# A change to a kernel

A Trainium2 kernel in raw Bass. Each change is traced through the code before it is run; then its result is given, and at the end why.

## The inputs

From the reference program:

~~~python
D_MODEL = 1024
BATCH = 1
SEQ = 256
DEPTH = 2
D_MIX = D_MODEL
GLA_HEADS = 4
GLA_DK = 64
GLA_DV = 128
GLA_QK = GLA_HEADS * GLA_DK
GLA_WIDTH = GLA_HEADS * GLA_DV
GLA_LOWRANK = 16
GLA_TAU = 16.0
GLA_CHUNK = 64
SSD_HEADS = 8
SSD_HEADDIM = 64
SSD_WIDTH = SSD_HEADS * SSD_HEADDIM
SSD_GROUPS = 2
SSD_STATE = 64
SSD_BC = SSD_GROUPS * SSD_STATE
SSD_CONV = 4
SSD_CONV_DIM = SSD_WIDTH + 2 * SSD_BC
SSD_CHUNK = 128
D_FF = 3584
N_EXPERTS = 8
TOP_K = 2
EPS = 1e-6
IN_SIZES = (GLA_QK, GLA_QK, GLA_WIDTH, GLA_WIDTH, GLA_LOWRANK,
            SSD_WIDTH, SSD_WIDTH, SSD_BC, SSD_BC, SSD_HEADS)
IN_SPLITS = [int(s) for s in np.cumsum(IN_SIZES)[:-1]]
D_IN_PROJ = int(sum(IN_SIZES))
DEPTH_2 = 1
GRID_W = 64
CTX_LEN = 256
N_MOD = 6
D_HY = 512
HY_ORDER = 2
HY_BANDS = 16
HY_EMB = 1 + 2 * HY_BANDS
HY_FFN = 64
HY_DECAY_TARGET = 1e-2
HY_FAST_PCT = 0.3
HY_SLOW_PCT = 1.5
NA_HEADS = 8
HEAD_DIM = 64
D_NA = NA_HEADS * HEAD_DIM
WIN_ROWS = 8
WIN_COLS = 16
ROPE_THETA = 10000.0
def setup_inputs(seed=0):
    out = dict(first_inputs(seed))
    for name, value in second_inputs(seed + 1).items():
        if name != "x":
            out[name + "_2"] = value
    return out
def setup_inputs(seed=0):
    import zlib
    import numpy as np
    out = dict(_drawn_inputs(seed))
    spreads = {}
    factors = {'gla_norm_w': 3.875,
     'conv_b': 3.036,
     'ssd_norm_w': 3.441,
     'norm1_g_2': 3.35,
     'b_in_2': 2.815,
     'hy_conv_b_2': 3.485,
     'hy_f1_b_2': 4.127,
     'hy_f2_b_2': 3.364,
     'hy_f3_b_2': 3.024,
     'hy_sin_freq_2': 6.095,
     'q_norm_g_2': 8.0,
     'k_norm_g_2': 22.097,
     'na_rpb_2': 64.0,
     'norm2_g_2': 8.0,
     'peer_u_2': 2.783}
    for name, (base, spread) in spreads.items():
        noise = np.random.default_rng([zlib.crc32(name.encode()), seed]).standard_normal(out[name].shape)
        drawn = base * np.exp(spread * noise) if base else spread * noise
        out[name] = jnp.asarray(drawn.astype(out[name].dtype))
    for name, factor in factors.items():
        out[name] = (out[name] * factor).astype(out[name].dtype)
    return out
~~~

## The kernel

This version passes the check below. Parts that the changes do not touch are left out, as marked.

~~~python
import math
from collections import deque
from contextlib import ExitStack
from itertools import chain
import numpy as np
import concourse.bass as bass
from concourse import mybir
ALU = mybir.AluOpType
ACT = mybir.ActivationFunctionType
AX = mybir.AxisListType
F32 = mybir.dt.float32
U32 = mybir.dt.uint32
# ... lines 13 to 39 left out
MS, NMS = layout([("gla", 128), ("ssd", 128), ("col", 256)])
HC, NHC = layout([("C", 512), ("S", 512), ("CI", 512), ("SI", 512), ("dec", 1024), ("ropeC", 256),
                  ("ropeS", 256), ("feats", 256)])
class Views:
    pass
class Tally:
    def __getattr__(self, name):
        return self
    def __call__(self, *args, **kw):
        return self
    def __enter__(self):
        return self
    def __exit__(self, *args):
        return False
class Count:
    def __init__(self, sems):
        self.sems, self.at, self.counting = sems, {}, True
        self.restart()
    def restart(self):
        self.n = dict.fromkeys(self.sems, 0)
        self.stage(next(iter(self.sems)))
    def stage(self, name):
        self.name, self.sem = name, self.sems[name]
    def mark(self, inst, name=None):
        inst.then_inc(self.sem, 1)
        self.n[self.name] += 1
        if name is not None:
            self.at[name] = self.now
        return inst
    @property
    def now(self):
        return (self.sem, self.n[self.name])
    def __getitem__(self, name):
        return self.at.get(name, (self.sem, 1)) if self.counting else self.at[name]
class Psum:
    def __init__(self, banks):
        self.banks, self.emptied = banks, {}
        self.restart()
    def restart(self):
        self.n, self.held, self.bank, self.before = {}, {}, {}, {}
    def place(self, name, among=range(8)):
        n = self.n.get(among, 0)
        i, self.n[among] = among[n % len(among)], n + 1
        self.before[name], self.held[i], self.bank[name] = self.held.get(i), name, self.banks[i]
        return self.banks[i]
    def free(self, name):
        return self.emptied.get(self.before[name])
class Ring:
    def __init__(self, bufs, halves, sems):
        self.bufs, self.halves, self.sems = bufs, halves, sems
        self.emptied, self.loaded, self.buf, self.slot, self.half = {}, {}, {}, {}, {}
        self.restart()
    def restart(self):
        self.n, self.order, self.held, self.before = 0, list(range(len(self.bufs))), {}, {}
        self.bytes = [0] * len(self.halves)
    def take(self, name, s, halves):
        self.bytes[halves[0]] += 16
        self.before[name] = list(dict.fromkeys(self.held[h] for h in halves if h in self.held))
        for h in halves:
            self.held[h] = name
        self.loaded[name] = (self.sems[halves[0]], self.bytes[halves[0]])
        return self.sems[halves[0]]
    def place(self, name):
        s = self.order[self.n // 2 % len(self.order)]
        self.n += 2
        self.buf[name], self.slot[name] = self.bufs[s], s
        return self.bufs[s], self.take(name, s, (2 * s, 2 * s + 1))
    def place_half(self, name):
        s = self.order[self.n // 2 % len(self.order)]
        h = 2 * s + self.n % 2
        self.n += 1
        self.buf[name], self.half[name] = self.halves[h], h
        return self.halves[h], self.take(name, s, (h,))
    def free(self, name):
        return [self.emptied[x] for x in self.before[name] if x in self.emptied]
STAGES = ("ada", "norm0", "mix0", "ffn0", "norm1", "mix1", "moe", "moe2", "second", "peer")
# ... lines 116 to 121 stand in the diff
    joins = {24: (NOWN + 2, NOWN + 3), 58: (NOWN + 4, NOWN + 5), 92: (NOWN + 6, NOWN + 7),
             96: (NOWN + 8, NOWN + 9)}
    for i in range(256):
        turn.extendleft(joins.get(i, ()))
        b = turn.popleft()
        turn.append(b)
        out.append((b, had.get(b)))
        had[b] = i
    return out
ROWS = row_places()
NROWS = NOWN + 10
QUARTERS = {r: (h, n) for h, rows in ((2, range(4)), (3, range(5, 12, 2)), *((h, range(16 * h - 48, 16 * h - 35, 4))
                                                                            for h in range(4, 8)))
            for n, r in enumerate(rows)}
QUERIED = {r + 2: h for r, (h, n) in QUARTERS.items() if n == 3}
SCORED = {r + 2: h for r, h in QUERIED.items()}
NDIAG = 8
def program(nc, T):
    with ExitStack() as ctx:
        def sb(name, n, dt=F32):
            return ctx.enter_context(nc.sbuf_tensor(name, [128, n], dt))[:, :]
        def sem(name):
            return ctx.enter_context(nc.semaphore(name))
        P = Count({s: sem(f"pe_{s}") for s in STAGES})
        V = Count({s: sem(f"dve_{s}") for s in STAGES})
        A = Count({s: sem(f"act_{s}") for s in STAGES})
        G = Count({s: sem(f"pool_{s}") for s in STAGES})
        pv = sb("pv", NPV)
        cs = sb("cs", NCS)
        ms = sb("ms", NMS, U32)
        xT = sb("xT", 2048).rearrange("p (k t) -> p k t", k=8)
        mods = sb("mods", 4 * 48)
        small = sb("small", 32)
        accb = sb("accb", 1024)
        selb = sb("sel", 1024)
        with ExitStack() as stage:
            hflat = stage.enter_context(nc.sbuf_tensor("h", [128, 2048], F32))[:, :]
            slots = [stage.enter_context(nc.sbuf_tensor(f"ring{i}", [128, SLOT], F32))[:, :] for i in range(NSLOT)]
            arena = stage.enter_context(nc.sbuf_tensor("arena", [128, ARENA], F32))[:, :]
        hflat_r = sb("h_r", 2048, F32R)
        slots_r = [sb(f"ring_r{i}", SLOT, F32R) for i in range(NSLOT)]
        arena_r = sb("arena_r", ARENA, F32R)
        hT = hflat.rearrange("p (k t) -> p k t", k=8)
        hc = arena[:, ARENA - NHC:ARENA]
        ring = Ring(slots, [s[:, c:c + 2048] for s in slots for c in (0, 2048)],
                    [sem(f"ring{i}_{h}_loaded") for i in range(NSLOT) for h in range(2)])
        ring_low = [s[:, c:c + 2048] for s in slots_r for c in (0, 2048)]
        psum = ctx.enter_context(nc.psum_tensor("ps", [128, 4096], F32))[:, :]
        ps = Psum([psum[:, 512 * i:512 * i + 512] for i in range(8)])
        in_pv, in_x, in_ones, in_cs, in_wide, in_sel, in_ms = [(sem(f"{n}_loaded"), 16) for n in
                                                      ("pv", "x", "ones", "cs", "wide", "sel", "ms")]
        row_sems = [sem(f"rows{i}_gathered") for i in range(NROWS)]
        in_c, in_c2, in_c2_again = [(sem(f"{n}_loaded"), 16 * k) for n, k in (("c", 1), ("c2", 2), ("c2_again", 1))]
        in_ctx, in_hc = (sem("ctx_loaded"), 16), (sem("hc_loaded"), 16)
        out_stored = (sem("out_stored"), 64)
        def pvc(name, i=0, n=1, rows=128):
            o = PV[name][0] + i
            return pv[0:rows, o:o + n]
        def cst(name, rows=128, cols=None):
            o, n = CS[name]
            return cs[0:rows, o:o + (cols or n)]
        def hcc(name, rows=128):
            o, n = HC[name]
            return hc[0:rows, o:o + n]
        def msk(name, n):
            return ms[:, MS[name][0]:MS[name][0] + n]
        def v4(x, k):
            return x.rearrange("p (k t) -> p k t", k=k)
        class Arena:
            def __init__(self, limit=ARENA):
                self.at, self.limit = 0, limit
            def __call__(self, n):
                a, self.at = self.at, self.at + n
                assert self.at <= self.limit, (self.at, self.limit)
                return arena[:, a:a + n]
# ... lines 197 to 201 left out
        class Ada:
            def __init__(self, name, w, n, s, ready, bias, outs, waste):
                self.name, self.w, self.n, self.s, self.ready = (name, n), w[n], n, s, ready
# ... lines 205 to 292 left out
        def second_memory():
# ... lines 294 to 314 left out
            m.yre, m.yim = v4(fb_[:, 0:1024], 2), v4(fb_[:, 1024:2048], 2)
            m.filt, m.gate = filt, v4(filt, 16)
            m.hy = [m.rn, m.tmp, hab, hcc("dec")[:, 0:512]]
# ... lines 318 to 493 left out
        def pe(e):
            def bank(name, among=range(8)):
                b = ps.place(name, among)
                if ps.free(name):
                    e.wait_ge(*ps.free(name))
                return b
# ... lines 500 to 518 left out
            def proj(tile, c0, nch, rhs, name, among=range(8), pairs=None):
                for m0 in range(0, nch, 2):
                    b = bank((*name, m0 // 2), among)
                    for j in range(2):
                        c = c0 + 128 * (m0 + j)
# ... lines 524 to 529 left out
            def norm_sum(name, p, among=HALF):
                if p == 0:
                    bank(name, among)
# ... lines 533 to 539 left out
            def norm_sums(name, among=HALF):
                bank(name, among)
                for k in (0, 1, 6, 7):
                    if k == 0:
                        e.wait_ge(*G[name, "added"])
                    elif k == 6:
# ... lines 546 to 572 left out
            def mixer(l):
# ... lines 574 to 578 left out
                P.mark(summed_as(b[0:16, 0:256], [(tile[:, k, 264:280], hT[:, k, :]) for k in range(8)],
                                 ("hT", "norm1", l)), ("alr", l))
                b = bank(("dt", l))
                P.mark(summed(b[0:8, 0:256], [(tile[:, k, 256:264], hT[:, k, :]) for k in range(8)]), ("dt", l))
                proj(tile, 0, 2, hT, ("bc", l))
# ... lines 584 to 592 left out
                proj(cols_of(("w_in", l, "xs")), 0, 4, hT, ("xs", l))
                done(("w_in", l, "xs"))
                arrived(("w_in", l, "qk"))
                proj(cols_of(("w_in", l, "qk")), 0, 4, hT, ("qk", l))
# ... lines 597 to 624 left out
                for t in range(2):
                    b = bank(("val", l, t))
                    P.mark(summed(b, [(hT[:, k, 128 * t:128 * t + 128], tile[:, k, :]) for k in range(8)]),
# ... lines 628 to 652 left out
                proj(cols_of(("w_in", l, "z")), 0, 4, hT, ("z", l))
# ... lines 654 to 673 left out
                for p in range(2):
                    b = bank(("g", l, p))
                    for j in range(2):
                        c = 128 * (2 * p + j)
                        last = summed(half(b, j), [(tile[:, k, c:c + 128], hT[:, k, :]) for k in range(8)])
# ... lines 679 to 785 left out
            def route():
# ... lines 787 to 789 left out
                for t in range(2):
                    last = summed_as(b[:, 8 * t:8 * t + 8],
                                     [(hT[:, k, 128 * t:128 * t + 128], m.rw[:, k, :]) for k in range(8)],
                                     ("hT", "norm2", 1))
                P.mark(last, "router")
                for t in range(2):
                    for q in range(2):
                        b = bank(("htm", t, q))
                        P.mark(turned(b, [hT[:, 4 * q + k, 128 * t:128 * t + 128] for k in range(4)]),
# ... lines 799 to 804 left out
            def experts(turn):
# ... lines 806 to 844 left out
                                last = three(ps.banks[3 + n], acts, (high[:, j, c], low[:, j, c]),
                                             f == 0 and h == 0 and j == 0, f == 6 and h == 1 and j == 1)
                        P.mark(last, ("md", turn, i, h))
                        done(("md", turn, i, h))
                def combine(x, pairs):
                    e.wait_ge(*A["ysb", turn, x])
                    e.wait_ge(*V["pw", turn, x])
                    for p in pairs:
                        b = bank(("mout", turn, x, p), WORK)
                        for j in range(2):
                            c = 128 * (2 * p + j)
                            last = e.matmul(half(b, j), m.ysb[:, c:c + 128], m.pw[x % 2], start=True, stop=True)
                        P.mark(last, ("mout", turn, x, p))
                prepare(0)
                for i in range(56):
                    x, f = divmod(i, 7)
                    if f == 0:
                        e.wait_ge(*V["xg low", turn, x])
                    first("mg", i)
                    if f == 1 and x:
                        combine(x - 1, (0, 1, 2))
                    first("mu", i)
                    if f == 1 and x:
                        combine(x - 1, (3,))
                    if i:
                        down(i - 1)
                    b = bank(("mt", turn, i), (2,))
                    e.wait_ge(*V["mact", turn, i])
                    P.mark(turned(b, [m.acts[i % 2][:, 128 * j:128 * j + 128] for j in range(4)]), ("mt", turn, i))
                    if f == 4 and x < 7:
                        prepare(x + 1)
                if turn == 0:
                    e.wait_ge(*V["flag"])
                    over.append(e.value_load(m.over, min_val=0, max_val=1))
                down(55)
                combine(7, (0, 1, 2, 3))
            for l in range(2):
                P.stage(f"norm{l}")
                mixer(l)
                if l == 0:
                    dense_ffn()
            over = []
            route()
            experts(0)
            P.at["moe done"] = P.now
            P.stage("moe2")
            with e.If(over.pop()):
                e.wait_ge(*V["moe done"])
                e.wait_ge(*A["moe done"])
                experts(1)
            with e.Else():
                e.wait_ge(*P["moe done"])
                e.sem_inc(P.sem, P.n["moe2"])
            P.stage("second")
            squares, factors = sq_of["final"]
            b = bank("final")
            e.wait_ge(*V["wsq"])
            for p in range(4):
                e.wait_ge(*A["final", "squares", p])
                for k in (2 * p, 2 * p + 1):
                    for t in range(2):
                        last = e.matmul(b[:, 2 * t:2 * t + 2], squares[:, k, 128 * t:128 * t + 128], wsq[:, k, :],
                                        start=(k == t == 0), stop=(k == 7), skip_group_check=True)
            P.mark(last, "final")
            m = se2
            b = bank("norm_x")
            for n, name in enumerate(("final", "norm_x")):
                e.wait_ge(*V["rstd", name])
                for t in range(2):
                    last = e.matmul(b[:, 256 * n + 128 * t:256 * n + 128 * t + 128],
                                    scr_end[:, 2048 + 2 * n + t:2049 + 2 * n + t].to_broadcast([128, 128]), ident,
                                    start=True, stop=True)
            P.mark(last, "factors")
            P.at["norm done"] = P.now
            def fill(n=1):
# ... lines 920 to 930 stand in the diff
                    if j:
                        P.mark(last, ("p2", c0, i))
                        if i == n - 1:
                            done(("w_in2", c0))
                    yield
            def piece_tm(i, rhs, ready):
                if i == 0:
                    arrived(("w_in2", 2560))
                tile = cols_of(("w_in2", 2560))
                b = bank(("p2", 2560, i))
                e.wait_ge(*A[ready, 7])
                t = i % 2
                P.mark(summed(b, [(rhs[:, k, 128 * t:128 * t + 128], tile[:, k, :]) for k in range(8)]
                              + [(ones[0:1, :], pvc("bv", 0, 512, rows=1))]), ("p2", 2560, i))
                if i == 3:
                    done(("w_in2", 2560))
                yield
            def branch(name, src, n, p):
                if p == 0:
                    arrived((name, n))
                tile = rows_of((name, n), 4, 512)
                b = bank((name, n, p))
                for j in range(2):
                    c = 128 * (2 * p + j)
                    last = summed(half(b, j), [(tile[:, k, c:c + 128], src[:, k, :]) for k in range(4)])
                    if j:
                        P.mark(last, (name, n, p))
                        if p:
                            done((name, n))
                    yield
            pieces = [piece(c0, i, 2, hT, "hT x") for c0 in (0, 512, 1024, 1536) for i in range(2)]
            pieces += [piece(2048, i, 4, hT if i < 2 else m.ctxT, "hT x" if i < 2 else "hT ctx") for i in range(4)]
            pieces += [piece_tm(i, hT if i < 2 else m.ctxT, "hT x" if i < 2 else "hT ctx") for i in range(4)]
            fill(2)
            norm_sums("norm_ctx", range(8))
            e.wait_ge(*in_hc)
            for i, (wname, rows) in enumerate((("f1w", 33), ("f2w", 64), ("f3w", 64))):
                b = bank(("sin", i))
                if i:
                    e.wait_ge(*A["sin", i - 1])
                src = hcc("feats", rows=33) if i == 0 else m.ha[0:64, :]
                P.mark(e.matmul(b[0:64, 0:256], pvc(wname, 0, 64, rows=rows), src, start=True, stop=True), ("sin", i))
                if i == 0:
                    spread("norm_ctx")
                fill(1)
            arrived("f4")
            f4 = ring.buf["f4"]
            for o in range(2):
                for dr in range(2):
                    for t in range(2):
                        b = bank(("f4", o, dr, t))
                        e.wait_ge(*A["sin", 2])
                        c0 = 1024 * o + 512 * dr
                        P.mark(e.matmul(b, m.ha[0:64, 128 * t:128 * t + 128], f4[0:64, c0:c0 + 512],
                                          start=True, stop=True), ("f4", o, dr, t))
                if o == 1:
                    done("f4")
                fill(1)
                b = bank(("abs", o))
                e.wait_ge(*V["abs", o])
                P.mark(e.matmul(b, ones, m.spare, start=True, stop=True), ("abs", o))
                fill(1)
                e.wait_ge(*V["even odd", o])
                for k in range(2):
                    s = slice(128 * k, 128 * k + 128)
                    for what, mat, x in (("re", m.DC, 0), ("im", m.DS, 2)):
                        b = bank(("filter", o, k, what))
# ... lines 998 to 1030 stand in the diff
                b = bank(("qksum", x))
                e.wait_ge(*A["qksq", x])
                for t in range(2):
                    for c in range(4):
                        at = 8 * t + 2 * c
                        last = e.matmul(b[:, at:at + 2], m.sq[:, c, 128 * t:128 * t + 128], bones[:, 0:128:64],
                                        start=True, stop=True)
                P.mark(last, ("qksum", x))
                fill(1)
                e.wait_ge(*V["rstd", ("qksum", x)])
                for p in range(2):
                    b = bank(("qknorm", x, p))
                    for j in range(2):
                        for t in range(2):
                            for o in range(2):
                                at = 8 * t + 4 * p + 2 * j + o
                                last = e.matmul(b[64 * o:64 * o + 64, 256 * j + 128 * t:256 * j + 128 * t + 128],
                                                m.r16[x][:, at:at + 1].to_broadcast([128, 64]), ident,
                                                start=True, stop=True)
                    P.mark(last, ("qknorm", x, p))
                if x != "kc":
                    for p in range(2):
                        b = bank(("rope", x, p))
                        e.wait_ge(*V["normed", x])
                        P.mark(e.matmul(b, cst("perm"), (m.qn if x == "q" else m.kn)[:, 2 * p:2 * p + 2, :],
                                          start=True, stop=True), ("rope", x, p))
            fill(1)
            halves = chain.from_iterable(pieces)
            its = [(h, t) for h in range(8) for t in range(2)]
            def scores(i):
                h, t = its[i]
                b = bank(("score", i))
                q = m.qn[:, h // 2, 128 * t:128 * t + 128]
                e.matmul(b[:, 0:256], q, m.kp[:, h, :], start=True, stop=True)
                P.mark(e.matmul(b[:, 256:512], q, m.kcp[:, h, :], start=True, stop=True), ("score", i))
            e.wait_ge(*V["kp"])
            e.wait_ge(*A["kcp"])
            for i in range(3):
                scores(i)
            for i, (h, t) in enumerate(its):
                if i == 0:
                    next(halves)
                b = bank(("turn", i))
                e.wait_ge(*V["scaled", i])
                P.mark(turned(b, [m.pt[i % 2][:, 128 * k:128 * k + 128] for k in range(4)]), ("turn", i))
                if i + 3 < len(its):
                    scores(i + 3)
                next(halves, None)
                if 3 <= i < 5:
                    next(halves, None)
                b = bank(("attended", i))
                e.wait_ge(*A["turn", i])
                r = slice(64 * (h % 2), 64 * (h % 2) + 64)
                P.mark(summed(b[r, 0:128], [(m.vs[k][:, 64 * h:64 * h + 64], m.pt[i % 2][:, 128 * k:128 * k + 128])
                                              for k in range(4)]), ("attended", i))
            for _ in halves:
                pass
            e.wait_ge(*A["attended", 15])
            for n in range(2):
                for p in range(2):
                    for _ in branch("w_na", m.yna, n, p):
                        pass
            for n in range(2):
                arrived(("w_out2", n))
                proj(cols_of(("w_out2", n)), 0, 4, m.gate, ("mix2", n), pairs=None if n else "merged2")
                done(("w_out2", n))
            m = pr
            P.stage("peer")
            norm_sums("norm_peer", range(8))
            spread("norm_peer")
            def query(h, i):
                tile = cols_of(("w_pq", h // 2))
                if i == 0:
                    arrived(("w_pq", h // 2))
                    bank(("pq", h), ASIDE)
                c, out = 256 * (h % 2) + 128 * (i // 2), half(ps.bank["pq", h], i // 2)
                for k in range(4 * (i % 2), 4 * (i % 2) + 4):
                    last = e.matmul(out, tile[:, k, c:c + 128], hT[:, k, :], start=(k == 0), stop=(k == 7))
# ... lines 1109 to 1112 left out
            def key_scores(h, among=(0, 1), name=None):
                arrived("keys")
                name = name or ("pscore", h)
                e.wait_ge(*A["pq", h, among[-1]])
                b = bank(name, ASIDE)
                for t in among:
# ... lines 1119 to 1123 left out
            def first_query(t, name):
# ... lines 1125 to 1127 left out
                for q in range(2):
                    for k in range(8):
                        if t == q == 0:
                            e.wait_ge(*A["hT peer", k])
                        last = e.matmul(half(b, q)[:, 128 * t:128 * t + 128], tile[:, k, 128 * q:128 * q + 128],
                                        hT[:, k, 128 * t:128 * t + 128], start=(k == 0), stop=(k == 7))
                P.mark(last, name)
            def tokens(t):
                for q in range(2):
                    b = bank(("tokens", t, q), (4 + 2 * t + q,))
                    P.mark(turned(b, [hT[:, 4 * q + k, 128 * t:128 * t + 128] for k in range(4)]), ("tokens", t, q))
# ... lines 1139 to 1168 left out
        def dve(e):
# ... lines 1170 to 1208 left out
            def ada(t):
                n = 4 // len(t.names)
                for h, name in enumerate(t.names):
                    tile = v4(ring.buf[name], n)
                    e.wait_ge(*ring.loaded[name])
                    e.wait_ge(*A[t.ready])
# ... lines 1215 to 1221 left out
            def some(pieces, n):
                for _ in range(n):
                    next(pieces, None)
# ... lines 1225 to 1227 left out
            first = chain.from_iterable(ada(t) for t in ada0[0:4])
# ... lines 1229 to 1231 left out
            def mixer(l):
                m = mx
                V.stage(f"mix{l}")
                hidden = chain.from_iterable(ada(t) for t in behind[f"mix{l}"])
# ... lines 1236 to 1265 left out
                def conv(k):
                    v(e.tensor_scalar(m.xc[:, k, :], m.xbc[:, k, 0:256], pvc(f"conv_w{l}", k), pvc(f"conv_b{l}", k),
                                      ALU.mult, ALU.add))
                    for j in range(1, 4):
                        v(e.scalar_tensor_tensor(m.xc[:, k, :], m.xbc[:, k, j:j + 256], pvc(f"conv_w{l}", 6 * j + k),
                                                 m.xc[:, k, :], ALU.mult, ALU.add), ("conv", l, k))
                e.wait_ge(*A["xin bc", l])
                conv(4)
                conv(5)
                e.wait_ge(*A["xin", l])
                for k in range(4):
                    conv(k)
# ... lines 1278 to 1403 left out
            def dense_ffn():
                V.stage("ffn0")
                hidden = chain.from_iterable(ada(t) for t in behind["ffn0"])
# ... lines 1407 to 1469 left out
            def experts(turn):
# ... lines 1471 to 1541 left out
                if turn == 0:
                    over.append(e.value_load(m.over, min_val=0, max_val=1))
                combined(7)
            for l in range(2):
                V.stage(f"norm{l}")
                norm(("norm1", l), xT, pvc(f"norm1_w{l}", 0, 8), mod[l][:, 8:16], hT, scr_end, l == 0)
                mixer(l)
                norm(("norm2", l), xT, pvc(f"norm2_w{l}", 0, 8), mod[l][:, 32:40], hT if l else fm.h, scr_end)
# ... lines 1550 to 1577 left out
            for k in range(8):
                v(e.scalar_tensor_tensor(hT[:, k, :], xT[:, k, :], gs[:, k:k + 1], ps.bank["norm_x"][:, 256:512],
# ... lines 1580 to 1587 left out
            for i, bname in enumerate(("f1b", "f2b", "f3b")):
# ... lines 1589 to 1594 left out
                p1, p2 = 6.28125, 0.0019350051879882812
                for part in (p1, p2, 2 * math.pi - p1 - p2):
# ... lines 1597 to 1623 left out
            e.wait_ge(*A["p2", 1024, 1])
            for k in range(12):
                v(e.tensor_scalar(m.zc[:, k, :], m.zh[:, k, 0:256], pvc("hcw", k), pvc("hcb", k), ALU.mult, ALU.add))
                for j in range(1, 3):
                    v(e.scalar_tensor_tensor(m.zc[:, k, :], m.zh[:, k, j:j + 256], pvc("hcw", 12 * j + k),
                                             m.zc[:, k, :], ALU.mult, ALU.add), ("conv in", 0) if k < 4 else None)
            for o in range(2):
                for t in range(2):
                    v(e.tensor_copy(m.y_tm[t], taken(("ytm", o, t))), ("ytm", o, t))
                    emptied(("ytm", o, t))
                for k in range(2):
                    e.wait_ge(*P["yim", o, k])
                    br, bi = ps.bank["yre", o, k], ps.bank["yim", o, k]
                    v(e.tensor_tensor(m.yre[:, k, :], br, m.kre[o][k], ALU.mult))
                    v(e.tensor_tensor(m.tmp, bi, m.kim[o][k], ALU.mult))
                    v(e.tensor_tensor(m.yre[:, k, :], m.yre[:, k, :], m.tmp, ALU.add))
                    v(e.tensor_tensor(m.yim[:, k, :], br, m.kim[o][k], ALU.mult))
                    v(e.tensor_tensor(m.tmp, bi, m.kre[o][k], ALU.mult))
                    emptied(("yre", o, k))
                    emptied(("yim", o, k))
                    v(e.tensor_tensor(m.yim[:, k, :], m.yim[:, k, :], m.tmp, ALU.subtract), ("spectrum", o, k))
                for c in range(4):
                    b = taken(("conv", o, c))
                    v(e.scalar_tensor_tensor(m.zc[:, c, :], m.zc[:, c, :], pvc("skip", 4 * o + c), b[:, 0:256],
                                             ALU.mult, ALU.add))
                    emptied(("conv", o, c))
                    v(e.tensor_tensor(m.zc[:, c, :], m.zc[:, c, :], m.zc[:, 4 + 4 * o + c, :], ALU.mult),
                      ("conv in", 1) if o == 0 else "hyena done")
            hidden = chain.from_iterable(ada(t) for t in behind["second"])
# ... lines 1653 to 1707 left out
            for i in range(4):
                two = m.gate[:, 2 * i:2 * i + 2, :]
                e.wait_ge(*A["hy", i])
                v(e.tensor_tensor(two, two, v4(m.hy[i], 2), ALU.mult))
# ... lines 1712 to 1726 left out
            norm("norm_peer", xT, pvc("norm2_g", 0, 8), mod[2][:, 32:40], hT, m.scr)
# ... lines 1728 to 1772 left out
            def gates(t, h):
                gate = m.gate[t][:, 16 * h:16 * h + 16]
                e.wait_ge(*A["gates", t, h])
# ... lines 1776 to 1794 left out
            for i in range(256):
# ... lines 1796 to 1802 left out
                if i % 16 == 0:
                    gates(*heads[j])
# ... lines 1805 to 1810 left out
                next(later, None)
# ... lines 1812 to 1815 left out
        def act(e):
# ... lines 1817 to 1829 left out
            def norm(name, src, ready, sh, dst, scratch, done):
                squares = v4(scratch[:, 0:2048], 8)
                for p in range(4):
                    e.wait_ge(*ready(p))
# ... lines 1834 to 1856 left out
            def mixer(l):
# ... lines 1858 to 1885 left out
                for k in (4, 0, 2):
                    e.wait_ge(*V["conv", l, k + 1])
# ... lines 1888 to 2024 left out
            for l in range(2):
                A.stage(f"norm{l}")
                norm(("norm1", l), xT, lambda p: V["x", "ffn", p] if l else in_x, mod[l][:, 0:8], hT, scr_end,
                     ("hT", "norm1", l))
                table(ACT.Exp)
                mixer(l)
                norm(("norm2", l), xT, lambda p: V["x", "mix", l, p], mod[l][:, 24:32], hT if l else fm.h, scr_end,
                     ("hT", "norm2", l))
                if l:
                    e.wait_ge(*V["x", "mix", l, 3])
                    e.dma_start(accb, T["cond"][1]).then_inc(in_c2_again[0], 16)
                    table(ACT.Exp)
                if l == 0:
                    dense_ffn()
            route()
            experts(0)
            A.at["moe done"] = A.now
            e.wait_ge(*V["flag"])
            over = e.value_load(mo.over, min_val=0, max_val=1)
            table(ACT.Sqrt)
            A.stage("moe2")
            with e.If(over):
                e.wait_ge(*P["moe done"])
                e.wait_ge(*V["moe done"])
                experts(1)
                e.wait_ge(*V["x", "moe"])
            with e.Else():
                e.wait_ge(*V["moe done"])
                e.sem_inc(A.sem, A.n["moe2"])
            A.stage("second")
            for p in range(4):
                a(v4(scr_end[:, 0:2048], 8)[:, 2 * p:2 * p + 2, :], xT[:, 2 * p:2 * p + 2, :], ACT.Square,
                  ("final", "squares", p))
            root("final", ps.bank["final"][:, 0:4:2], D, scr_end[:, 2048:2050])
            A.at["norm done"] = A.now
            m = se2
            e.wait_ge(*V["second sum"])
            a(scr_end[:, 2050:2052], scr_end[:, 2050:2052], ACT.Sqrt, ("root", "norm_x"), scale=1.0 / D, bias=eps)
            for k in range(8):
                e.wait_ge(*V["scaled", "norm_x", k])
                a(hT[:, k, :], hT[:, k, :], ACT.Identity, ("hT x", k), bias=mod[2][:, k:k + 1])
            def fill():
                if pieces:
                    pieces.pop(0)()
            def biased(c0, i, dst, col):
                def f():
                    b = taken(("p2", c0, i))
                    for j in range(2):
                        k = 2 * (i % 2) + j
                        a(dst[:, k, :], half(b, j), ACT.Identity, ("p2", c0, i), bias=pvc("b_in", col + k))
                    emptied(("p2", c0, i))
                return f
            def values(i, dst):
                def f():
                    a(dst[:, i % 2, :], taken(("p2", 2560, i)), ACT.Copy)
                    emptied(("p2", 2560, i))
                return f
            pieces = [biased(512 * n, i, m.zh[:, 4 * n:4 * n + 4, 1:257], 4 * n) for n in range(3) for i in range(2)]
            pieces += [biased(1536, i, m.qn, 12) for i in range(2)]
            pieces += [biased(2048, i, m.kn if i < 2 else m.kc, 16) for i in range(4)]
            pieces += [values(i, m.v_tm if i < 2 else m.vc_tm) for i in range(4)]
            fill()
            norm("norm_ctx", m.ctxT, lambda p: in_ctx, mod[3][:, 0:8], m.ctxT, m.scr, "hT ctx")
            for i in range(3):
                e.wait_ge(*V["phase", i])
                a(m.ha[0:64, :], m.ha[0:64, :], ACT.Sin, ("sin", i))
                fill()
            for o in range(2):
                fill()
                for i, x in enumerate((m.tmp, m.rn, m.spare, m.tmp)):
                    e.wait_ge(*V["f4", o, i])
                    if i == 3:
                        e.wait_ge(*V["abs 0 1", o])
                    if i == 0 and o:
                        e.wait_ge(*P["abs", 0])
                    a(x, m.fb[i], ACT.Abs, ("abs", o, i))
                fill()
            while pieces:
                fill()
            A.at["hyena done"] = A.now
            e.wait_ge(*P["hyena done"])
            e.wait_ge(*V["hyena done"])
            def hy(i):
                a(m.hy[i], taken(("w_hy", i // 2, i % 2)), ACT.Copy, ("hy", i))
                emptied(("w_hy", i // 2, i % 2))
            pieces = [biased(3072 + 512 * n, i, m.gate[:, 4 * n:4 * n + 4, :], 24 + 4 * n)
# ... lines 2111 to 2116 stand in the diff
            e.wait_ge(*G["kcp zero"])
            e.wait_ge(*V["normed", "kc"])
            for h in range(8):
                r = slice(64 * (h % 2), 64 * (h % 2) + 64)
                a(m.kcp[r, h, :], m.kc[r, h // 2, :], ACT.Copy, "kcp")
            e.wait_ge(*V["kp"])
            def context_score(i):
                a(m.sc[i % 2][:, 256:512], taken(("score", i))[:, 256:512], ACT.Copy, ("context score", i), scale=0.125)
            def weights(i):
                c3 = 4 * (i % 2)
                e.wait_ge(*V["peak", i])
                if i > 1:
                    e.wait_ge(*P["attended", i - 2])
                a(m.pt[i % 2], m.sc[i % 2], ACT.Exp, ("weights", i), bias=m.st[:, c3:c3 + 1],
                  accum_out=m.st[:, c3 + 1:c3 + 2])
            context_score(0)
            weights(0)
            context_score(1)
            for i in range(16):
                h, t = divmod(i, 2)
                if i + 1 < 16:
                    weights(i + 1)
                a(m.pt[i % 2], taken(("turn", i)), ACT.Copy, ("turn", i))
                emptied(("turn", i))
                if i + 2 < 16:
                    context_score(i + 2)
                if i < 5 and i != 1:
                    hy(max(i - 1, 0))
                elif i == 1 or i % 2 == 0:
                    fill()
                r = slice(64 * (h % 2), 64 * (h % 2) + 64)
                a(m.yna[r, h // 2, 128 * t:128 * t + 128], taken(("attended", i))[r, 0:128], ACT.Copy, ("attended", i))
                emptied(("attended", i))
            while pieces:
                fill()
            a(m.filt, m.filt, ACT.Sigmoid, "sigmoid")
            table(ACT.Sqrt)
            m = pr
            A.stage("peer")
            norm("norm_peer", xT, lambda p: V["x", "second", p], mod[2][:, 24:32], hT, m.scr, "hT peer")
            def query(h):
                b = taken(("pq", h))
                if h > 1:
                    e.wait_ge(*P["pscore", h - 2])
                a(m.qt[h % 2], v4(b, 2), ACT.Copy, ("pq", h, 1))
                emptied(("pq", h))
            def key_scores(h):
                b = taken(("pscore", h))
                a(m.sbufs[:, h], b.rearrange("p (t q n) -> p t q n", t=2, q=2), ACT.Copy, ("pscore", h, 1))
                A.at["pscore", h, 0] = A.now
                emptied(("pscore", h))
            def first_head(t, query, scores):
                c = slice(128 * t, 128 * t + 128)
                a(m.qt[0][:, :, c], v4(taken(query), 2)[:, :, c], ACT.Copy, ("pq", 0, t))
                emptied(query)
                a(m.sbufs[:, 0, t], taken(scores).rearrange("p (t q n) -> p t q n", t=2, q=2)[:, t], ACT.Copy,
                  ("pscore", 0, t))
                emptied(scores)
            def exp_gates(t, h):
                gate = m.gate[t][:, 16 * h:16 * h + 16]
                e.wait_ge(*V["margins", t, h])
                a(gate, gate, ACT.Exp, ("gates", t, h))
            def gelu(i):
                e.wait_ge(*V["dots", i])
                a(m.coef[:, i:i + 1], m.dots[:, i:i + 1], ACT.Gelu, ("gelu", i))
            def diagonal(i):
                e.wait_ge(*V["coef", i])
                if i >= NDIAG:
                    e.wait_ge(*P["rows", i - NDIAG])
                a(m.diag[:, i % NDIAG, :], ident, ACT.Copy, ("diag", i), scale=m.coef[:, i:i + 1])
            first_head(0, ("pq first", 0), ("pscore first", 0))
            first_head(1, ("pq", 0), ("pscore", 0))
            exp_gates(0, 0)
            query(1)
            key_scores(1)
            for i in range(256):
                if i in QUERIED:
                    query(QUERIED[i])
                if i - 2 in SCORED:
                    key_scores(SCORED[i - 2])
                if i % 16 == 8 and i < 240:
                    exp_gates(*divmod(i // 16 + 1, 8))
                gelu(i)
                diagonal(i)
        def pool(e):
            def g(inst, name=None):
                G.mark(inst, name)
                e.wait_ge(*G.now)
            def add_squares(name, squares):
                for p in range(1, 3):
                    for q in range(0 if p == 1 else 2, p + 1):
                        e.wait_ge(*A[name, "squares", q])
                    g(e.tensor_tensor(squares[:, 0:2, :], squares[:, 0:2, :], squares[:, 2 * p:2 * p + 2, :], ALU.add),
                      (name, "added"))
            stage_squares = v4(scr_end[:, 0:2048], 8)
            m = mx
            for l in range(2):
                G.stage(f"mix{l}")
                e.wait_ge(*A[("hT", "norm1", l), 7])
                for z in (m.xbc[:, :, 0:3], m.kep, m.bpad, m.gm, m.ktp, m.attm, m.spad):
                    g(e.memset(z, 0.0), ("zero", l))
                e.wait_ge(*V["ktp", l])
                g(e.memset(m.s1, 0.0), ("zero2", l))
                add_squares(("norm2", l), stage_squares)
                if l == 0:
                    add_squares(("norm1", 1), stage_squares)
            m = se2
            G.stage("second")
# ... lines 2225 to 2392 left out
~~~

## The check

Each version is built for the chip and then run in the instruction-level simulator with its race detector on. The run must end, and the outputs must be finite and agree with the reference within bounds. A version can fail by a data race, a semaphore race, a deadlock, NaN or inf, wrong values, a read of memory that it has not written, or a refusal by the build. The simulator fills memory that was never written with NaN and refuses most reads of bytes that still belong to an earlier tile.

## Change 1, to the kernel above

~~~diff
--- before.py
+++ after.py
@@ -116,6 +116,8 @@
 HALF = (4, 5, 6, 7)
 WORK = (5, 6, 7)
 ASIDE = (2, 3, 6, 7)
+HELD = (0, 1)
+REST = (2, 3, 4, 5, 6, 7)
 NOWN = 7
 def row_places():
     turn, had, out = deque(range(NOWN + 2)), {}, []
@@ -920,11 +922,11 @@
                 for _ in range(min(n, len(pieces))):
                     for _ in pieces.pop(0):
                         pass
-            def piece(c0, i, n, rhs, ready):
+            def piece(c0, i, n, rhs, ready, among=range(8)):
                 if i == 0:
                     arrived(("w_in2", c0))
                 tile = cols_of(("w_in2", c0))
-                b = bank(("p2", c0, i))
+                b = bank(("p2", c0, i), among)
                 for j in range(2):
                     c = 128 * (2 * (i % 2) + j)
                     last = summed_as(half(b, j), [(tile[:, k, c:c + 128], rhs[:, k, :]) for k in range(8)], ready)
@@ -998,33 +1000,40 @@
                         P.mark(summed(b, [(mat[:, t, s], m.fb[x + t]) for t in range(2)]), ("filter", o, k, what))
             for _ in range(3):
                 fill(1)
+            gates = chain.from_iterable(piece(3072, i, 2, hT, "hT x", HELD) for i in range(2))
             for o in range(2):
+                among = REST if o else range(8)
                 e.wait_ge(*V["conv in", o])
                 for t in range(2):
-                    b = bank(("ytm", o, t))
+                    b = bank(("ytm", o, t), among)
                     P.mark(turned(b, [m.zc[:, c, 128 * t:128 * t + 128] for c in range(4)]), ("ytm", o, t))
+                if o:
+                    next(gates)
                 for k in range(2):
                     s = slice(128 * k, 128 * k + 128)
-                    br = bank(("yre", o, k))
+                    br = bank(("yre", o, k), among)
                     e.wait_ge(*V["ytm", o, 1])
                     P.mark(summed(br, [(m.DC[:, t, s], m.y_tm[t]) for t in range(2)]), ("yre", o, k))
-                    bi = bank(("yim", o, k))
+                    bi = bank(("yim", o, k), among)
                     P.mark(summed(bi, [(m.DS[:, t, s], m.y_tm[t]) for t in range(2)]), ("yim", o, k))
                     fill(1)
                 fill(1)
+                if o:
+                    next(gates)
                 e.wait_ge(*V["spectrum", o, 1])
                 for c in range(4):
                     s = slice(128 * c, 128 * c + 128)
-                    b = bank(("conv", o, c))
+                    b = bank(("conv", o, c), among)
                     P.mark(summed(b[:, 0:256], [(m.yre[:, k, s], m.DCI[:, k, :]) for k in range(2)]
                                     + [(m.yim[:, k, s], m.DSI[:, k, :]) for k in range(2)]), ("conv", o, c))
             fill(len(pieces))
             P.at["hyena done"] = P.now
+            next(gates)
+            next(gates)
             e.wait_ge(*V["hyena done"])
             e.wait_ge(*A["hyena done"])
-            pieces = [piece(c0, i, 2, hT, "hT x") for c0, i in ((3072, 0), (3072, 1), (3584, 0))]
+            pieces = [piece(3584, i, 2, hT, "hT x") for i in range(2)]
             pieces.append(branch("w_hy", m.zc, 0, 0))
-            pieces.append(piece(3584, 1, 2, hT, "hT x"))
             pieces += [branch("w_hy", m.zc, n, p) for n, p in ((0, 1), (1, 0), (1, 1))]
             pieces += [piece(c0, i, 2, hT, "hT x") for c0 in (4096, 4608) for i in range(2)]
             for x in ("q", "k", "kc"):
@@ -2111,6 +2120,8 @@
                       for n in range(4) for i in range(2)]
             for x, xx in (("q", m.qn), ("k", m.kn), ("kc", m.kc)):
                 a(m.sq, xx, ACT.Square, ("qksq", x))
+                if x == "q":
+                    fill()
                 root(("qksum", x), ps.bank["qksum", x][:, 0:16], 64, m.r16[x])
                 emptied(("qksum", x))
                 fill()
~~~

### Trace

**1. The hunks, in order.**
- Constants: `HELD = (0, 1)` and `REST = (2, ..., 7)`, new rotation keys for `Psum.place`.
- `piece` gains `among`, passed to `bank(("p2", c0, i), among)`.
- PE hyena loop: the two pieces of `("w_in2", 3072)` become a generator `gates` on banks 0 and 1. One half is issued after the `ytm` turns of o=1, one before its `spectrum` wait, two after `P.at["hyena done"]`. The o=1 banks `ytm`, `yre`, `yim`, `conv` rotate over `REST`. The PE list afterwards begins 3584/0, 3584/1, w_hy(0,0), w_hy(0,1), w_hy(1,0), w_hy(1,1), 4096/0, ...
- ACT q/k/kc loop: one more `fill()` after the `Square` of `"q"`.

**2. Banks of the early gates.** `n.get(among, 0)` gives `("p2", 3072, 0)` bank 0 and `("p2", 3072, 1)` bank 1. `before` is read from `held`, which all rotations share, so `ps.free(name)` names the real last holder of bank 0. Could the change of rotation skip a wait? No: `self.before[name], self.held[i], ... = self.held.get(i), name, ...` is keyed by bank, not by rotation. In o=1, `ytm` gets 2, 3; `yre`/`yim` get 4, 5, 6, 7; `conv` gets 2, 3, 4, 5. Each of those waits for its previous holder.

**3. Accumulation inside a gate pair.** The first half of bank 0 is summed, then `yre`/`yim` groups run in banks 4 to 7, then the second half. The Trainium skill's page on PSUM says a first matmul clears written bits only in its own bank and quadrants. Nothing else is placed in bank 0 in between unless a `range(8)` piece lands there. The first half is already complete, so clearing its bits for the second leaves its data. This closes.

**4. A `range(8)` piece during o=1.** The PE `pieces` list has 8 + 4 + 4 = 16 entries. Fills before the o loop: 2, 3, 4, 3 = 12. In o=0 there are 3 more, so one remains, `("p2", 2560, 3)`, issued in o=1 at k=0 with `range(8)`. If that rotation stood at 0 it would wait for `("p2", 3072, 0)` to be emptied. ACT would do that only after `e.wait_ge(*P["hyena done"])`, which lies later on PE: a cycle. The rotation's position depends on calls in left-out mixer lines, so this stays open as possible only.

**5. The weight tile.** `arrived(("w_in2", 3072))` now precedes the `done(("w_in2", 2560))` of the last `piece_tm`. Whether the load needs that slot depends on `NSLOT` and the ring order, both left out. No finding.

**6. Gate destination.** Could `m.gate` be written while `m.filt` is still read? PE writes only PSUM early. ACT's `biased(3072 + ...)` still stands after `e.wait_ge(*P["hyena done"])` and `e.wait_ge(*V["hyena done"])`. The early halves read `hT`, ready under `"hT x"` and already read by earlier pieces. This closes.

**7. ACT order against PE order in the q/k/kc loop.** The ACT list is 3072/0, 3072/1, 3584/0, 3584/1, 4096/0, 4096/1, 4608/0, 4608/1.
- q: `fill()` takes 3072/0 and, after `root`, 3072/1. Both are marked on PE before it waits for `A["hyena done"]`. Closed.
- k: `fill()` takes 3584/0, which PE issues at its q `fill(1)`.
- kc: `fill()` takes 3584/1, which PE issues at its k `fill(1)`.

So four ACT pieces are consumed by the end of this loop, where the earlier version consumed three. PE has no dependence here that the extra fill breaks.

**8. PE pieces entering the attention loop.** PE runs `fill(1)` three times in the x loop and once after: 3584/0, 3584/1, w_hy(0,0), w_hy(0,1). What remains for `halves`, two yields each, is w_hy(1,0) = halves 1, 2; w_hy(1,1) = 3, 4; 4096/0 = 5, 6; and so on. The calls are:
- i=0: one before `turn`, one after: halves 1, 2.
- i=1: half 3.
- i=2: half 4.
- i=3: halves 5, 6, because of `if 3 <= i < 5: next(halves, None)`.

`P.mark(last, ("p2", c0, i))` stands under `if j`, so `("p2", 4096, 0)` is marked in half 6, at PE's i=3.

**9. ACT in the attention loop.** i=0: `weights(1)`, turn 0, `context_score(2)`, `hy(0)`, attended 0. w_hy(0,0) exists already. i=1: `weights(2)`, turn 1, `context_score(3)`, then `elif i == 1 or i % 2 == 0: fill()`. That is the fifth ACT piece: `biased(4096, 0, ...)`, whose first line is `b = taken(("p2", c0, i))`. The body of `taken` is left out; as the only guard between the PE result and ACT's read, it is the wait for that mark.

Can PE reach i=3 while ACT stands there?
- PE i=1: waits `A["turn", 1]`, issued before ACT's fill. Passes, then attended 1 is marked.
- PE i=2: `e.wait_ge(*V["scaled", 2])`. ACT's `weights(2)` was issued before the fill, so this can be met. Turn 2, `scores(5)` and half 4 follow. Score banks wait at most for older holders.
- PE i=2 then executes `e.wait_ge(*A["turn", 2])` before `("attended", 2)`.

ACT marks `("turn", 2)` only in its own i=2, behind the fill of i=1. ACT therefore waits for PE's i=3, and PE waits for ACT's i=2. The Trainium skill's page on PSUM calls ScalarE's queue strict FIFO and says matmuls start and complete in program order. Neither queue can step past its wait.

**10. Does the earlier version escape this, so that the count is right?** There the ACT loop had three fills, so the fill at i=1 took 3584/1. PE's halves then began with 3584/1, as its list was 3072/0, 3072/1, 3584/0, w_hy(0,0), 3584/1, .... It was complete after i=0. `hy(1)` at ACT i=2 needed w_hy(0,1), halves 3 and 4, finished at PE i=2 before the wait on turn 2. ACT had marked turn 2 before `hy(1)`. The counts agree with a passing version. The change moved ACT one piece ahead while PE places w_hy(1,0) and w_hy(1,1) before 4096/0.

**11. A way out through other engines?** `A["turn", 2]` is incremented only by ACT, and `("p2", 4096, 0)` only by PE at half 6. DVE issues neither. The remaining `hy` reads, w_hy(0,1) to w_hy(1,1), lie after the stuck fill and do not matter.

**12. Weighing.** The cycle of step 9 is closed on every schedule: ACT at its i=1 fill, PE at `A["turn", 2]`. The bank 0 cycle of step 4 would come earlier, but only for one rotation position, and it is of the same kind. No unguarded access precedes either in the printed lines. The forecast is a hang in the attention loop.

Verdict before the run: it deadlocks (chance of passing: 4 in 100).

### Result

The version deadlocked.

~~~text
DeadlockException: Deadlock detected!
simulate(): machine quiescent with 9 timeline(s) still parked — deadlock:
  Core 0: ACT waits for PE, PE waits for ACT.
  The program has branches, so an instruction said to be still to come may never run.
  Core 0: ACT is stuck at I-32517 (Activation, kernel.py:1827): pe_second (Sem108) is 83 and must be >= 84. PE I-16210 (Matmult, kernel.py:510) would add 1, but comes 4 instructions after I-16206, where PE is stuck; 58 more instructions would add to it.
  Core 0: PE is stuck at I-16206 (EventSemaphore, just before kernel.py:510): act_second (Sem128) is 92 and must be >= 95. ACT I-32517 (Activation, kernel.py:1827) would add 1, but ACT is stuck at it; 73 more instructions would add to it.
  Core 0: PL is stuck at I-34755 (EventSemaphore, just before kernel.py:2220): act_peer (Sem129) is 0 and must be >= 1. ACT I-32747 (Activation, kernel.py:1827) would add 1, but comes 144 instructions after I-32517, where ACT is stuck; 558 more instructions would add to it.
  Core 0: SP is stuck at I-1679 (DMACopy, kernel.py:398): pe_second (Sem108) is 83 and must be >= 93. PE I-16210 (Matmult, kernel.py:510) would add 1, but comes 4 instructions after I-16206, where PE is stuck; 58 more instructions would add to it.
  Core 0: DVE is stuck at I-24685 (TensorScalarPtr, kernel.py:1694): act_second (Sem12
~~~

## Trying a fix

ACT stands at `a(m.pt[i % 2], taken(("turn", i)), ...)` for i=0. PE stands in `bank(("turn", 0))`. By counted marks, PE's 84th is turn 0, and ACT's 93rd to 95th are turn 0, `context_score(2)` and `hy(0)`. From `qksum` of q onward, `range(8)` places w_hy(0,0) at offset 13 and turn 0 at 21: one bank, emptied only by `hy(0)`. The change's shorter `pieces` list moved w_hy(0,0) there from offset 16. Now w_hy(0,1) holds 16, and turn 1 reuses it before `hy(1)`. Step 9's fill of 4096/0 at i=1 is a third, later cycle. The DVE text is cut. A repair must have ACT drain in PE's new order: `hy(0)` before the loop, `hy(1)` to `hy(3)` at i=0 to 2, fills afterwards. Doing this on ACT leaves PE's weight order alone.

~~~diff
--- before.py
+++ after.py
@@ -2144,4 +2144,5 @@
             weights(0)
             context_score(1)
+            hy(0)
             for i in range(16):
                 h, t = divmod(i, 2)
@@ -2152,7 +2153,7 @@
                 if i + 2 < 16:
                     context_score(i + 2)
-                if i < 5 and i != 1:
-                    hy(max(i - 1, 0))
-                elif i == 1 or i % 2 == 0:
+                if i < 3:
+                    hy(i + 1)
+                elif i < 5 or i % 2 == 0:
                     fill()
                 r = slice(64 * (h % 2), 64 * (h % 2) + 64)
~~~

Turns 0 and 1 now reuse banks already drained. PE completes w_hy(1,0), w_hy(1,1), 4096/0, 4096/1, 4608/0 and 4608/1 by i=0, 2, 3, 4, 6 and 8; ACT reads them at i=1, 2, 3, 4, 6 and 8, each after its own turn copy. All four remaining gate pieces are used. Risks are earlier writes to `m.rn`, `m.tmp`, `hab` and the decay area against left-out DVE lines, and rotated banks in the later stage; both look small. Chance of passing: 83 in 100.

The patched version passed the check.

The run confirms that the deadlock is gone and that no later wait or race stops the run; the patched version was not run on a chip. It does not test `hy(0)` and the loop's order apart, so neither hunk is proven alone. The patch cures the fault and keeps the early halves on banks 0 and 1. It gives up ACT's gate fill at i=1, now at i=3. The try's "must" is too strict.

## Why change 1 failed

The rule is the code's `ps.free(name)` wait: a placement waits until the bank's last holder has been emptied. Before the change turn 0's bank had last held 3584/0, emptied by ACT's `kc` fill, while w_hy(0,0) held turn 1's bank and `hy(0)` came early enough. A chip would hang too: these are real semaphore waits, and an unsatisfiable set of them is the hang the Trainium skill's debugging page describes.

The trace in hindsight. The forecast was right. The cause was wrong: step 9 decided it, with a later cycle that is real in the code but never reached.

Step 9, "turn 0, `context_score(2)`, `hy(0)`, attended 0": ACT stops at turn 0. That w_hy(0,0) exists is true, but turn 0 needs its bank emptied.

Step 11, "The remaining `hy` reads ... do not matter": turn 1's bank needs `hy(1)`, which stood in i=2. For the same reason step 9's "Passes, then attended 1 is marked" is false: PE could not get past `bank(("turn", 1))`. Step 9's "Turn 2, `scores(5)` and half 4 follow" is false too: turn 2, at offset 28, reuses the bank of w_hy(1,0), at 20, which needs `hy(2)`, and that stood in i=3.

Step 12, "ACT at its i=1 fill, PE at `A["turn", 2]`": from there turn 2 would need 5 more ACT marks; the message needs 3.

The run passed the doubts of steps 4 and 5, both resting on left-out lines. The patched version lacks step 9's cycle: its first loop fill is at i=3, and PE issues half 6 before it waits for ACT's turn 3.

To carry over. When work is added, dropped or reordered under a rotating bank allocator, list the placements, find the bank's last holder for each, whichever rotation placed it, and check that the emptying engine reaches that release without first waiting on the new occupant or on anything queued behind it.
